# A change to a kernel

A Trainium2 kernel in Tile. Each change is traced through the code before it is run; then its result is given, and at the end why.

## The inputs

From the reference program:

~~~python
D_MODEL = 1024
BATCH = 1
SEQ = 256
DEPTH = 2
MLA_HEADS = 8
MLA_Q_RANK = 256
MLA_KV_RANK = 128
MLA_NOPE = 64
MLA_ROPE = 32
MLA_V = 64
MOBA_HEADS = 8
MOBA_HEAD_DIM = 64
MOBA_BLOCK = 256
MOBA_TOPK = 3
MOBA_Q_CHUNK = 32
RET_HEADS = 4
RET_QK_DIM = 64
RET_V_DIM = 128
RET_CHUNK = 128
RET_THETA = 10000.0
ROPE_THETA = 500000.0
PARTIAL_ROPE_DIV = 4
ATTN_Q_BLOCK = 128
D_FF = 4 * D_MODEL
NORM_EPS = 1e-6
GN_EPS = 1e-5
NEG_INF = -1e30
MOBA_W = MOBA_HEADS * MOBA_HEAD_DIM
RET_QK_W = RET_HEADS * RET_QK_DIM
RET_V_W = RET_HEADS * RET_V_DIM
MLA_OUT_W = MLA_HEADS * MLA_V
IN_SPLIT_SIZES = (MLA_Q_RANK, MLA_KV_RANK, MLA_ROPE,
                  MOBA_W, MOBA_W, MOBA_W,
                  RET_QK_W, RET_QK_W, RET_V_W, RET_V_W,
                  D_MODEL, D_MODEL, D_MODEL)
IN_COLS = sum(IN_SPLIT_SIZES)
IN_SPLIT_IDX = tuple(int(i) for i in np.cumsum(IN_SPLIT_SIZES)[:-1])
kernel_name = "hybrid_mla_moba_retention_block"
_drawn_inputs = setup_inputs
def setup_inputs(seed: int = 0) -> dict:
    key = jax.random.key(seed)
    ks = jax.random.split(key, 18)
    def dense(k, shape):
        return jax.random.normal(k, shape, jnp.float32) * (shape[-2] ** -0.5)
    def gain(k, shape):
        return 1.0 + 0.02 * jax.random.normal(k, shape, jnp.float32)
    L = DEPTH
    return {
        "x": jax.random.normal(ks[0], (BATCH, SEQ, D_MODEL), jnp.float32),
        "attn_norm": gain(ks[1], (L, D_MODEL)),
        "w_in": dense(ks[2], (L, D_MODEL, IN_COLS)),
        "mla_q_norm": gain(ks[3], (L, MLA_Q_RANK)),
        "mla_kv_norm": gain(ks[4], (L, MLA_KV_RANK)),
        "mla_w_q_up": dense(ks[5], (L, MLA_Q_RANK, MLA_HEADS * (MLA_NOPE + MLA_ROPE))),
        "mla_w_kv_up": dense(ks[6], (L, MLA_KV_RANK, MLA_HEADS * (MLA_NOPE + MLA_V))),
        "ret_gn_w": gain(ks[7], (L, RET_V_W)),
        "ret_gn_b": 0.02 * jax.random.normal(ks[8], (L, RET_V_W), jnp.float32),
        "w_branch_mla": dense(ks[9], (L, MLA_OUT_W, D_MODEL)),
        "w_branch_moba": dense(ks[10], (L, MOBA_W, D_MODEL)),
        "w_branch_ret": dense(ks[11], (L, RET_V_W, D_MODEL)),
        "w_out": dense(ks[12], (L, D_MODEL, D_MODEL)),
        "mlp_norm": gain(ks[13], (L, D_MODEL)),
        "w_mlp_up": dense(ks[14], (L, D_MODEL, D_FF)),
        "w_mlp_down": dense(ks[15], (L, D_FF, D_MODEL)),
        "final_norm": gain(ks[16], (D_MODEL,)),
    }
def setup_inputs(seed=0):
    import zlib
    import numpy as np
    out = dict(_drawn_inputs(seed))
    spreads = {}
    factors = {'attn_norm': 2.888,
     'mla_q_norm': 8.0,
     'mla_kv_norm': 8.0,
     'ret_gn_w': 6.8,
     'ret_gn_b': 7.147,
     'final_norm': 8.154,
     'mlp_norm': 5.223}
    for name, (base, spread) in spreads.items():
        noise = np.random.default_rng([zlib.crc32(name.encode()), seed]).standard_normal(out[name].shape)
        drawn = base * np.exp(spread * noise) if base else spread * noise
        out[name] = __import__('jax').numpy.asarray(drawn.astype(out[name].dtype))
    for name, factor in factors.items():
        out[name] = (out[name] * factor).astype(out[name].dtype)
    return out
~~~

## The kernel

This version passes the check below.

~~~python
from contextlib import ExitStack
import concourse.bass as bass
import concourse.tile as tile
from concourse import mybir
from concourse._compat import with_exitstack
F32 = mybir.dt.float32
F32R = mybir.dt.float32r
AF = mybir.ActivationFunctionType
ALU = mybir.AluOpType
AX = mybir.AxisListType
P = 128
D = 1024
S = 256
NT = S // P
L = 2
KD = D // P
DFF = 4096
NF = DFF // P
EPS = 1e-6
GN_EPS = 1e-5
NEG_INF = -1e30
MLA_H, MLA_QR, MLA_KVR, NOPE, ROPE, VD = 8, 256, 128, 64, 32, 64
QKD = NOPE + ROPE
MB_H, MB_D = 8, 64
RT_H, RT_K, RT_V = 4, 64, 128
C_MLA = range(0, 416)
C_MQ, C_MK, C_MV = range(416, 928), range(928, 1440), range(1440, 1952)
C_RQK, C_RV, C_RG = range(1952, 2464), range(2464, 2976), 2976
C_GMLA, C_GMOBA, C_GRET = 3488, 4512, 5536
C_QNOPE = [QKD * h + i for h in range(MLA_H) for i in range(NOPE)]
C_QROPE = [
    QKD * h + NOPE + 16 * half + i for p in range(0, MLA_H, 2) for half in range(2) for h in (p, p + 1) for i in range(16)
]
C_KV = [P * h + o + i for o in (0, NOPE) for h in range(MLA_H) for i in range(64)]
def weight_plan():
    plan = []
    def block(key, name, kt, cols, per):
        for j in range(0, kt, per):
            plan.append(((*key, j // per), name, (j, per), cols))
    def span(c, n):
        return range(c, c + n)
    for l in range(L):
        block((l, "b0"), "w_in", KD, C_MLA, 2)
        block((l, "mq"), "w_in", KD, C_MQ, 2)
        block((l, "mk"), "w_in", KD, C_MK, 2)
        block((l, "qrope"), "mla_w_q_up", 2, C_QROPE, 2)
        block((l, "qnope"), "mla_w_q_up", 2, C_QNOPE, 2)
        block((l, "kvup"), "mla_w_kv_up", 1, C_KV, 1)
        block((l, "mv"), "w_in", KD, C_MV, 2)
        for n in range(KD):
            block((l, "gmla", n), "w_in", KD, span(C_GMLA + P * n, P), KD)
        for n in range(KD):
            block((l, "gmoba", n), "w_in", KD, span(C_GMOBA + P * n, P), KD)
        for j in range(4):
            block((l, "bmla", j), "w_branch_mla", 4, span(2 * P * j, 2 * P), 4)
        block((l, "rqk"), "w_in", KD, C_RQK, 2)
        block((l, "rv"), "w_in", KD, C_RV, 2)
        for n in range(4):
            block((l, "rg", n), "w_in", KD, span(C_RG + P * n, P), KD)
        for j in range(4):
            block((l, "bmoba", j), "w_branch_moba", 4, span(2 * P * j, 2 * P), 4)
        for n in range(KD):
            block((l, "gret", n), "w_in", KD, span(C_GRET + P * n, P), KD)
        for j in range(4):
            block((l, "bret", j), "w_branch_ret", 4, span(2 * P * j, 2 * P), 4)
        for n in range(KD):
            block((l, "wout", n), "w_out", KD, span(P * n, P), KD)
        for f in range(NF + 1):
            if f < NF:
                block((l, "up", f), "w_mlp_up", KD, span(P * f, P), KD)
            if f > 0:
                plan.append(((l, "down", f - 1, 0), "w_mlp_down", (f - 1, 1), range(D)))
    at, offset = {}, 0
    for key, name, (j, n), cols in plan:
        at[key] = (offset, n, len(cols))
        offset += P * n * len(cols)
    return plan, at, offset
K_ID = 0
K_MASK = K_ID + P
K_DEC = K_MASK + 2 * P
K_COS_MLA = K_DEC + RT_H * 3 * P
K_SIN_MLA = K_COS_MLA + NT * 32
K_COS_MB = K_SIN_MLA + NT * 32
K_SIN_MB = K_COS_MB + NT * 8
K_COS_RT = K_SIN_MB + NT * 8
K_SIN_RT = K_COS_RT + NT * 32
K_END = K_SIN_RT + NT * 32
G_ATT, G_MLP, G_FIN = 0, L * KD, 2 * L * KD
G_CQ = G_FIN + KD
G_GN = G_CQ + L * 3
G_END = G_GN + L * 2 * RT_H
@with_exitstack
def trunk(ctx: ExitStack, tc: tile.TileContext, x, wts, consts, gains, out):
    nc = tc.nc
    _, where, _ = weight_plan()
    cp = ctx.enter_context(tc.tile_pool(name="cp", bufs=1))
    wp = ctx.enter_context(tc.tile_pool(name="wp", bufs=1))
    sb = ctx.enter_context(tc.tile_pool(name="sb", bufs=1))
    ps = ctx.enter_context(tc.tile_pool(name="ps", bufs=1, space=bass.MemoryType.PSUM))
    X = [cp.tile([P, 2, S], F32, name=f"x{i}") for i in range(KD // 2)]
    K = cp.tile([P, K_END], F32, name="K")
    G = cp.tile([P, G_END], F32, name="G")
    nc.scalar.dma_start(G, gains)
    ident = K[:, K_ID : K_ID + P]
    mask = K[:, K_MASK : K_MASK + 2 * P]
    neghalf = cp.tile([P, 8], F32, name="neghalf")
    nc.gpsimd.memset(neghalf, -0.5)
    ones = cp.tile([P, 8], F32, name="ones")
    nc.gpsimd.memset(ones, 1.0)
    zf = cp.tile([1, P], F32, name="zf")
    nc.gpsimd.memset(zf, 0.0)
    zero = cp.tile([1, P], F32R, name="zero")
    nc.vector.tensor_copy(zero, zf)
    krx = [cp.tile([P, P], F32, name=f"krx{t}") for t in range(NT)]
    for t in range(NT):
        nc.gpsimd.memset(krx[t], 0.0)
    def load_w(*key):
        offset, n, c = where[key]
        sz = n * c
        raw = wp.tile([P, 1024], F32, name="raw", bufs=4)
        nc.sync.dma_start(
            raw[:, :sz], bass.AP(tensor=wts.tensor, offset=wts.offset + offset, ap=[[sz, P], [1, sz]])
        )
        hi = wp.tile([P, 1024], F32R, name="whi", bufs=6)
        lo = wp.tile([P, 1024], F32R, name="wlo", bufs=6)
        nc.scalar.activation(hi[:, :sz], raw[:, :sz], AF.Copy)
        nc.vector.tensor_sub(lo[:, :sz], raw[:, :sz], hi[:, :sz].bitcast(F32))
        return (
            hi[:, :sz].rearrange("p (k c) -> p k c", k=n),
            lo[:, :sz].rearrange("p (k c) -> p k c", k=n),
        )
    def acc_tile(name="acc"):
        return ps.tile([P, 512], F32, name=name, tag="acc", bufs=4)
    def misc_tile(name="misc"):
        return ps.tile([P, 512], F32, name=name, tag="misc", bufs=4)
    def w2k(name):
        return sb.tile([P, 512], F32, name=name, tag="w2k", bufs=W2K)
    def t4(name):
        return sb.tile([P, 4, S], F32R, name=name, tag="t4", bufs=T4)
    def three(o, ah, al, bh, bl, start, stop):
        nc.tensor.matmul(o, ah, bh, start=start, stop=False)
        nc.tensor.matmul(o, ah, bl, start=False, stop=False)
        nc.tensor.matmul(o, al, bh, start=False, stop=stop)
    def gain(c):
        return G[:, c : c + 1]
    def halves(tile_):
        return tile_.rearrange("p (two s) -> p two s", two=2)
    def small(name):
        return sb.tile([P, 8], F32, name=name, tag="st", bufs=12)
    def split(src, hi, lo, scale):
        nc.scalar.activation(hi, src, AF.Copy, scale=scale)
        nc.vector.scalar_tensor_tensor(lo, src, scale, hi.bitcast(F32), op0=ALU.mult, op1=ALU.subtract)
    def split_plain(src, hi, lo):
        nc.scalar.activation(hi, src, AF.Copy)
        nc.vector.tensor_sub(lo, src, hi.bitcast(F32))
    def chunk(n):
        return X[n // 2][:, n % 2, :]
    class Normed:
        def __init__(self, g0):
            self.g0 = g0
            self.hi = [t4(f"xh{i}") for i in range(2)]
            self.lo = [t4(f"xl{i}") for i in range(2)]
            self.sum = sb.tile([P, S], F32, name="sqsum", bufs=1)
        def take(self, n):
            x_n = chunk(n)
            split(x_n, self.hi[n // 4][:, n % 4, :], self.lo[n // 4][:, n % 4, :], gain(self.g0 + n))
            if n == 0:
                nc.gpsimd.tensor_mul(self.sum, x_n, x_n)
            else:
                sq = sb.tile([P, S], F32, name="xsq", bufs=2)
                nc.gpsimd.tensor_mul(sq, x_n, x_n)
                nc.gpsimd.tensor_add(self.sum, self.sum, sq)
        def k(self, k):
            return self.hi[k // 4][:, k % 4, :], self.lo[k // 4][:, k % 4, :]
        def stats(self):
            pt = misc_tile("pss")
            for t in range(NT):
                nc.tensor.matmul(pt[:, t : t + 1], self.sum[:, P * t : P * t + P], ones[:, 0:1], start=True, stop=True)
            self.r = inv_rms(pt)
            self.col = [self.r[:, t : t + 1] for t in range(NT)]
        def stats_row(self):
            pb = along_free(self.r)
            self.row = sb.tile([P, S], F32, name="rrow", bufs=2)
            nc.scalar.activation(self.row, pb, AF.Copy)
    def inv_rms(pt):
        v = small("ms")
        nc.vector.tensor_scalar(v[:, 0:NT], pt[:, 0:NT], 1.0 / D, EPS, op0=ALU.mult, op1=ALU.add)
        nc.gpsimd.tensor_tensor(v[:, NT : 2 * NT], v[:, 0:NT], neghalf[:, 0:NT], op=ALU.pow)
        return v[:, NT : 2 * NT]
    def along_free(r):
        pb = misc_tile("prb")
        for t in range(NT):
            nc.tensor.transpose(pb[:, P * t : P * t + P], r[:, t : t + 1].to_broadcast([P, P]), ident)
        return pb[:, 0:S]
    def project(l, key, xn, n, done=None, before=None):
        accs = []
        def unit(j):
            if j == 0:
                accs.extend(acc_tile() for _ in range(NT))
            if before:
                before(j)
            wh, wl = load_w(l, key, j)
            for kk in range(2):
                k = 2 * j + kk
                ah, al = xn.k(k)
                for t in range(NT):
                    sl = slice(P * t, P * t + P)
                    three(accs[t][:, :n], ah[:, sl], al[:, sl], wh[:, kk, :], wl[:, kk, :], k == 0, k == KD - 1)
            if j == 3:
                done(accs)
        for j in range(KD // 2):
            prog.append(((key, j), lambda j=j: unit(j)))
    def project_t(l, key, n, xn, o):
        wh, wl = load_w(l, key, n, 0)
        for k in range(KD):
            xh, xl = xn.k(k)
            three(o, wh[:, k, :], wl[:, k, :], xh, xl, k == 0, k == KD - 1)
    def rope(xv, c0, s0, t, n, h, w=None):
        w = w or n
        cos = K[:, c0 + t * w : c0 + t * w + n][:, None, None, :].to_broadcast([P, h, 2, n])
        sin = K[:, s0 + t * w : s0 + t * w + n][:, None, None, :].to_broadcast([P, h, 2, n])
        a = sb.tile([P, 512], F32, name="ropea", bufs=1)
        b = sb.tile([P, 512], F32, name="ropeb", bufs=1)
        av = a[:, : 2 * h * n].rearrange("p (h two n) -> p h two n", h=h, two=2)
        bv = b[:, : 2 * h * n].rearrange("p (h two n) -> p h two n", h=h, two=2)
        nc.vector.tensor_mul(av, xv, cos)
        nc.vector.tensor_mul(bv, xv, sin)
        nc.vector.tensor_sub(xv[:, :, 0, :], av[:, :, 0, :], bv[:, :, 1, :])
        nc.vector.tensor_add(xv[:, :, 1, :], av[:, :, 1, :], bv[:, :, 0, :])
    def attention_head(o, qT, kT, vs, scale):
        got = {}
        def scores():
            s_ps = misc_tile("ps_s")
            q, k = qT(), kT()
            nc.tensor.matmul(s_ps[:, 0:P], q[:, 0:P], k[:, 0:P], start=True, stop=True)
            nc.tensor.matmul(s_ps[:, P : 3 * P], q[:, P:S], k[:, 0:S], start=True, stop=True)
            p = sb.tile([P, 3 * P], F32, name="prob", bufs=3)
            m = small("smx")
            nc.vector.tensor_tensor_reduce(
                p[:, 0:P], s_ps[:, 0:P], mask[:, P : 2 * P], 1.0, NEG_INF, ALU.add, ALU.max, m[:, 0:1]
            )
            nc.vector.tensor_tensor_reduce(
                p[:, P : 3 * P], s_ps[:, P : 3 * P], mask, 1.0, NEG_INF, ALU.add, ALU.max, m[:, 1:2]
            )
            nc.vector.tensor_scalar(m[:, 2:4], m[:, 0:2], -scale, None, op0=ALU.mult)
            spans = ((0, P), (P, 3 * P))
            for i, (a, b) in enumerate(spans):
                nc.scalar.activation(
                    p[:, a:b], p[:, a:b], AF.Exp, bias=m[:, 2 + i : 3 + i], scale=scale, accum_out=m[:, 4 + i : 5 + i]
                )
            nc.vector.reciprocal(m[:, 6:8], m[:, 4:6])
            for i, (a, b) in enumerate(spans):
                nc.vector.tensor_scalar(p[:, a:b], p[:, a:b], m[:, 6 + i : 7 + i], None, op0=ALU.mult)
            got["p"] = p
        def turn():
            pt = misc_tile("ps_pt")
            for i, src in enumerate((0, P, 2 * P)):
                nc.tensor.transpose(pt[:, P * i : P * i + P], got["p"][:, src : src + P], ident)
            pT = sb.tile([P, 3 * P], F32, name="probT", bufs=2)
            nc.scalar.activation(pT, pt[:, : 3 * P], AF.Copy)
            got["pT"] = pT
        def values():
            dst, v, pT = o(), vs(), got["pT"]
            nc.tensor.matmul(dst, v[0], pT[:, 0:S], start=True, stop=False)
            nc.tensor.matmul(dst[:, P:S], v[1], pT[:, S : 3 * P], start=False, stop=True)
        return scores, turn, values
    def attention(oT, qT, kT, vs, scale, first):
        o_ps = {}
        def o_of(h):
            if h % 2 == 0:
                o_ps[h // 2] = misc_tile("po")
            return o_ps[h // 2][64 * (h % 2) : 64 * (h % 2) + 64, 0:S]
        def out(h):
            i = h // 2
            split_plain(o_ps[i][:, 0:S], oT[0][:, i, :], oT[1][:, i, :])
        for h in range(8):
            steps = attention_head(
                lambda h=h: o_of(h), lambda h=h: qT(h), lambda h=h: kT(h), lambda h=h: vs(h), scale
            )
            for lag, step in zip((0, 2, 3), steps):
                at(first + h + lag, step)
            if h % 2:
                at(first + h + 3, lambda h=h: out(h))
    def gates(l, key, xn):
        th = []
        acc = []
        def unit(n):
            if n % 2 == 0:
                acc.append(acc_tile())
            project_t(l, key, n, xn, acc[-1][:, S * (n % 2) : S * (n % 2) + S])
            if n % 2:
                z = w2k("th")
                nc.vector.tensor_mul(halves(z), halves(acc[-1]), xn.row[:, None, :].to_broadcast([P, 2, S]))
                nc.scalar.activation(z, z, AF.Tanh, scale=0.5)
                th.append(z)
        for n in range(KD):
            prog.append(((key, n), lambda n=n: unit(n)))
        return th
    def branch(l, key, oT, th, merged, mT=None):
        def unit(j):
            acc = acc_tile()
            wh, wl = load_w(l, key, j, 0)
            for i in range(2):
                cs = slice(P * i, P * i + P)
                for k in range(4):
                    three(
                        acc[:, S * i : S * i + S], wh[:, k, cs], wl[:, k, cs], oT[0][:, k, :], oT[1][:, k, :], k == 0, k == 3
                    )
            if len(merged) <= j:
                m = w2k("merged")
                merged.append(m)
                nc.vector.scalar_tensor_tensor(m, th[j], 1.0, acc, op0=ALU.add, op1=ALU.mult)
            else:
                nc.vector.scalar_tensor_tensor(th[j], th[j], 1.0, acc, op0=ALU.add, op1=ALU.mult)
                nc.vector.tensor_add(merged[j], merged[j], th[j])
            if mT is not None:
                if not mT:
                    mT.extend(([t4("mTh0"), t4("mTh1")], [t4("mTl0"), t4("mTl1")]))
                hi, lo = (o[j // 2][:, 2 * (j % 2) : 2 * (j % 2) + 2, :].rearrange("p k s -> p (k s)") for o in mT)
                split_plain(merged[j], hi, lo)
        for j in range(4):
            prog.append(((key, j), lambda j=j: unit(j)))
    prog, steps = [], {}
    def at(slot, step):
        steps.setdefault(slot, []).append(step)
    def slot(key, j):
        return [k for k, _ in prog].index((key, j))
    def run():
        for i, (_, unit) in enumerate(prog):
            unit()
            for step in steps.get(i, ()):
                step()
        prog.clear()
        steps.clear()
    def layer(l, xn, before):
        c0 = []
        c, mla, mqkv, rqkv = {}, {}, {}, {}
        def b0_done(accs):
            if l == 0:
                nc.sync.dma_start(K, consts)
            xn.stats()
            for t in range(NT):
                ct = w2k("c0")
                c0.append(ct)
                nc.scalar.activation(ct[:, :416], accs[t][:, :416], AF.Copy, scale=xn.col[t])
                m = small("ssc")
                junk = sb.tile([P, S], F32, name="junk", tag="xsq", bufs=2)
                nc.scalar.activation(junk, ct[:, 0:MLA_QR], AF.Square, accum_out=m[:, 0:1])
                nc.scalar.activation(junk[:, :MLA_KVR], ct[:, MLA_QR : MLA_QR + MLA_KVR], AF.Square, accum_out=m[:, 1:2])
                nc.vector.tensor_scalar(m[:, 2:3], m[:, 0:1], 1.0 / MLA_QR, EPS, op0=ALU.mult, op1=ALU.add)
                nc.vector.tensor_scalar(m[:, 3:4], m[:, 1:2], 1.0 / MLA_KVR, EPS, op0=ALU.mult, op1=ALU.add)
                nc.gpsimd.tensor_tensor(m[:, 4:6], m[:, 2:4], neghalf[:, 0:2], op=ALU.pow)
                nc.vector.tensor_scalar(ct[:, 0:MLA_QR], ct[:, 0:MLA_QR], m[:, 4:5], None, op0=ALU.mult)
                kv = ct[:, MLA_QR : MLA_QR + MLA_KVR]
                nc.vector.tensor_scalar(kv, kv, m[:, 5:6], None, op0=ALU.mult)
                kr = ct[:, 384:416].rearrange("p (h two n) -> p h two n", h=1, two=2)
                rope(kr, K_COS_MLA, K_SIN_MLA, t, 16, 1, 32)
                for i in range(2):
                    dst = krx[t][:, 64 * (1 - i) : 64 * (1 - i) + 64].rearrange("p (two n) -> p two n", two=2)
                    nc.vector.tensor_copy(dst[:, :, 16 * i : 16 * i + 16], kr[:, 0, :, :])
        project(l, "b0", xn, 416, b0_done, before)
        def moba_done(key):
            def done(accs):
                dst = mqkv[key] = [w2k(key) for _ in range(NT)]
                for t in range(NT):
                    nc.scalar.activation(dst[t], accs[t], AF.Copy, scale=xn.col[t])
                    if key != "mv":
                        xv = dst[t].rearrange("p (h d) -> p h d", h=MB_H)[:, :, 0:16]
                        rope(xv.rearrange("p h (two n) -> p h two n", two=2), K_COS_MB, K_SIN_MB, t, 8, MB_H)
            return done
        project(l, "mq", xn, 512, moba_done("mq"))
        at(slot("mq", 1), xn.stats_row)
        project(l, "mk", xn, 512, moba_done("mk"))
        def c_turn():
            c["h"], c["l"] = t4("cTh"), t4("cTl")
            mla["Q"] = sb.tile([P, MLA_H, S], F32, name="Q", bufs=1)
            KK = mla["K"] = sb.tile([P, MLA_H, S], F32, name="KK", bufs=1)
            mla["v"] = [w2k("vml") for _ in range(NT)]
            pts = [misc_tile("pct") for _ in range(2)]
            for k in range(3):
                pt = pts[k // 2][:, (k % 2) * S : (k % 2) * S + S]
                for t in range(NT):
                    nc.tensor.transpose(pt[:, P * t : P * t + P], c0[t][:, P * k : P * k + P], ident)
            pkr = pts[1][:, S : 2 * S]
            for t in range(NT):
                nc.tensor.transpose(pkr[:, P * t : P * t + P], krx[t], ident)
            for k in range(3):
                pt = pts[k // 2][:, (k % 2) * S : (k % 2) * S + S]
                split(pt, c["h"][:, k, :], c["l"][:, k, :], gain(G_CQ + 3 * l + k))
            krT = sb.tile([P, S], F32, name="krT", bufs=1)
            nc.scalar.activation(krT, pkr, AF.Copy)
            nc.vector.tensor_copy(KK[0:64, 1::2, :], krT[0:64, None, :].to_broadcast([64, 4, S]))
            nc.vector.tensor_copy(KK[64:P, 0::2, :], krT[64:P, None, :].to_broadcast([64, 4, S]))
        at(slot("mk", 1), c_turn)
        def nope(dst, w, ks):
            for b in range(2):
                acc = acc_tile()
                for i in range(2):
                    cs = slice(P * (2 * b + i), P * (2 * b + i) + P)
                    for j, k in enumerate(ks):
                        three(
                            acc[:, S * i : S * i + S], w[0][:, j, cs], w[1][:, j, cs], c["h"][:, k, :], c["l"][:, k, :],
                            j == 0, j == len(ks) - 1,
                        )
                nc.scalar.activation(dst[0:64, 4 * b : 4 * b + 4 : 2, :], halves(acc)[0:64], AF.Copy)
                nc.scalar.activation(dst[64:P, 4 * b + 1 : 4 * b + 4 : 2, :], halves(acc)[64:P], AF.Copy)
        def qrope():
            wh, wl = load_w(l, "qrope", 0)
            qr = mla["qr"] = halves(w2k("qr"))
            for t in range(NT):
                acc = acc_tile()
                sl = slice(P * t, P * t + P)
                for k in range(2):
                    three(acc[:, :S], c["h"][:, k, sl], c["l"][:, k, sl], wh[:, k, :], wl[:, k, :], k == 0, k == 1)
                nc.scalar.activation(qr[:, t, :], acc[:, :S], AF.Copy)
                rope(qr[:, t, :].rearrange("p (h two n) -> p h two n", h=4, two=2), K_COS_MLA, K_SIN_MLA, t, 32, 4)
        def qnope():
            nope(mla["Q"], load_w(l, "qnope", 0), (0, 1))
        def kvup():
            wh, wl = load_w(l, "kvup", 0)
            nope(mla["K"], (wh[:, :, 0:512], wl[:, :, 0:512]), (2,))
            for t in range(NT):
                acc = acc_tile()
                sl = slice(P * t, P * t + P)
                three(acc, c["h"][:, 2, sl], c["l"][:, 2, sl], wh[:, 0, 512:1024], wl[:, 0, 512:1024], True, True)
                nc.scalar.activation(mla["v"][t], acc, AF.Copy)
        def qr_turn():
            pq = misc_tile("pqr")
            for i in range(2):
                for t in range(NT):
                    nc.tensor.transpose(
                        pq[:, (2 * i + t) * P : (2 * i + t + 1) * P], mla["qr"][:, t, P * i : P * i + P], ident
                    )
            for b in range(2):
                src = halves(pq)[64 * b : 64 * b + 64]
                nc.vector.tensor_copy(mla["Q"][64:P, 2 * b :: 4, :], src)
                nc.vector.tensor_copy(mla["Q"][0:64, 2 * b + 1 :: 4, :], src)
        prog.append((("qrope", 0), qrope))
        prog.append((("qnope", 0), qnope))
        prog.append((("kvup", 0), kvup))
        project(l, "mv", xn, 512, moba_done("mv"))
        at(slot("mv", 0), qr_turn)
        omlaT, omobaT, oretT = [], [], []
        th_mla = gates(l, "gmla", xn)
        first = slot("mv", 1)
        at(first, lambda: omlaT.extend((t4("omlah"), t4("omlal"))))
        attention(
            omlaT, lambda h: mla["Q"][:, h, :], lambda h: mla["K"][:, h, :],
            lambda h: [v[:, VD * h : VD * h + VD] for v in mla["v"]], QKD**-0.5, first,
        )
        th_moba = gates(l, "gmoba", xn)
        merged, mT = [], []
        branch(l, "bmla", omlaT, th_mla, merged)
        first = slot("gmla", 6)
        at(first, lambda: omobaT.extend((t4("omobah"), t4("omobal"))))
        qkT = {}
        def moba_turn(i):
            pt = misc_tile("pqk")
            for a, key in enumerate(("mq", "mk")):
                for t in range(NT):
                    nc.tensor.transpose(
                        pt[:, (2 * a + t) * P : (2 * a + t + 1) * P], mqkv[key][t][:, P * i : P * i + P], ident
                    )
            qkT[i] = sb.tile([P, 2, S], F32, name="mobaT", tag="qkT", bufs=3)
            nc.vector.tensor_copy(qkT[i].rearrange("p j s -> p (j s)"), pt)
        for i in range(4):
            at(first + 2 * i - 1, lambda i=i: moba_turn(i))
        attention(
            omobaT,
            lambda h: qkT[h // 2][64 * (h % 2) : 64 * (h % 2) + 64, 0, :],
            lambda h: qkT[h // 2][64 * (h % 2) : 64 * (h % 2) + 64, 1, :],
            lambda h: [v[:, 64 * h : 64 * h + 64] for v in mqkv["mv"]], MB_D**-0.5, first,
        )
        def ret_done(key):
            def done(accs):
                dst = rqkv[key] = [w2k(key) for _ in range(NT)]
                for t in range(NT):
                    nc.scalar.activation(dst[t], accs[t], AF.Copy, scale=xn.col[t])
                    if key == "rqk":
                        xv = dst[t].rearrange("p (h two n) -> p h two n", h=2 * RT_H, two=2)
                        rope(xv, K_COS_RT, K_SIN_RT, t, 32, 2 * RT_H)
            return done
        rT, or_ps, aT, rg, oret = [], [], {}, [], []
        def ret_turn(a):
            pt = misc_tile("prt")
            for i in range(2):
                for t in range(NT):
                    nc.tensor.transpose(
                        pt[:, (2 * i + t) * P : (2 * i + t + 1) * P],
                        rqkv["rqk"][t][:, 256 * a + P * i : 256 * a + P * i + P], ident,
                    )
            dst = sb.tile([P, 2, S], F32, name="retT", tag="qkT", bufs=3)
            nc.vector.tensor_copy(dst.rearrange("p j s -> p (j s)"), pt)
            rT.append(dst)
        def ret_scores(h):
            i, pb = h // 2, 64 * (h % 2)
            qT, kT = rT[0][pb : pb + 64, i, :], rT[1][pb : pb + 64, i, :]
            s_ps = misc_tile("ps_r")
            nc.tensor.matmul(s_ps[:, 0:S], kT[:, 0:P], qT, start=True, stop=True)
            nc.tensor.matmul(s_ps[:, S : 3 * P], kT[:, P:S], qT[:, P:S], start=True, stop=True)
            aT[h] = sb.tile([P, 3 * P], F32, name="retA", tag="prob", bufs=3)
            nc.vector.tensor_mul(aT[h], s_ps[:, : 3 * P], K[:, K_DEC + 384 * h : K_DEC + 384 * h + 384])
        def ret_values(h):
            if h == 0:
                or_ps.extend(misc_tile("por") for _ in range(NT))
            rv, cs = rqkv["rv"], slice(RT_V * h, RT_V * h + RT_V)
            nc.tensor.matmul(or_ps[0][:, cs], aT[h][:, 0:P], rv[0][:, cs], start=True, stop=True)
            nc.tensor.matmul(or_ps[1][:, cs], aT[h][:, P:S], rv[0][:, cs], start=True, stop=False)
            nc.tensor.matmul(or_ps[1][:, cs], aT[h][:, S : 3 * P], rv[1][:, cs], start=False, stop=True)
        def group_norm():
            for t in range(NT):
                o = w2k("oret")
                oret.append(o)
                st = sb.tile([P, RT_H, 6], F32, name="gst", bufs=2)
                mv = sb.tile([P, RT_H, 2], F32, name="gmv", bufs=2)
                ve = small("gve")
                for h in range(RT_H):
                    nc.vector.bn_stats(st[:, h, :], or_ps[t][:, RT_V * h : RT_V * h + RT_V])
                    nc.vector.bn_aggr(mv[:, h, :], st[:, h, :])
                nc.vector.tensor_scalar(ve[:, 0:RT_H], mv[:, :, 1], GN_EPS, None, op0=ALU.add)
                nc.gpsimd.tensor_tensor(ve[:, RT_H : 2 * RT_H], ve[:, 0:RT_H], neghalf[:, 0:RT_H], op=ALU.pow)
                for h in range(RT_H):
                    cs = slice(RT_V * h, RT_V * h + RT_V)
                    nc.vector.tensor_scalar(
                        o[:, cs], or_ps[t][:, cs], mv[:, h, 0:1], ve[:, RT_H + h : RT_H + h + 1],
                        op0=ALU.subtract, op1=ALU.mult,
                    )
        def oret_turn(i):
            if i == 0:
                oretT.extend((t4("oreth"), t4("oretl")))
            pt = misc_tile("pot")
            y = w2k("oy")
            for kk in range(2):
                k = 2 * i + kk
                cs = slice(S * kk, S * kk + S)
                for t in range(NT):
                    nc.tensor.transpose(
                        pt[:, (2 * kk + t) * P : (2 * kk + t + 1) * P], oret[t][:, P * k : P * k + P], ident
                    )
                g = G_GN + 2 * RT_H * l + k
                nc.vector.tensor_scalar(y[:, cs], pt[:, cs], gain(g), gain(g + RT_H), op0=ALU.mult, op1=ALU.add)
            nc.vector.scalar_tensor_tensor(y, y, 0.5, rg[i], op0=ALU.mult, op1=ALU.mult)
            split_plain(y, *(o[:, 2 * i : 2 * i + 2, :].rearrange("p k s -> p (k s)") for o in oretT))
        project(l, "rqk", xn, 512, ret_done("rqk"))
        project(l, "rv", xn, 512, ret_done("rv"))
        rg_acc = []
        def rg_unit(n):
            if n % 2 == 0:
                rg_acc.append(acc_tile())
            acc = rg_acc[-1]
            project_t(l, "rg", n, xn, acc[:, S * (n % 2) : S * (n % 2) + S])
            if n % 2:
                z, th = w2k("rg"), w2k("tg")
                nc.vector.tensor_mul(halves(z), halves(acc), xn.row[:, None, :].to_broadcast([P, 2, S]))
                nc.scalar.activation(th, z, AF.Tanh, scale=0.5)
                nc.vector.scalar_tensor_tensor(z, th, 1.0, z, op0=ALU.add, op1=ALU.mult)
                rg.append(z)
        for n in range(RT_H):
            prog.append((("rg", n), lambda n=n: rg_unit(n)))
        branch(l, "bmoba", omobaT, th_moba, merged)
        th_ret = gates(l, "gret", xn)
        branch(l, "bret", oretT, th_ret, merged, mT)
        for a in range(2):
            at(slot("rv", 1 + a), lambda a=a: ret_turn(a))
        for h in range(RT_H):
            at(slot("rg", 0) + h, lambda h=h: ret_scores(h))
            at(slot("rg", 1) + h, lambda h=h: ret_values(h))
        at(slot("bmoba", 1), group_norm)
        for i in range(2):
            at(slot("gret", 0) + i, lambda i=i: oret_turn(i))
        xm = []
        def out_part(w, acc, ks):
            for k in ks:
                mh, ml = (o[k // 4][:, k % 4, :] for o in mT)
                three(acc[:, :S], w[0][:, k, :], w[1][:, k, :], mh, ml, k == 0, k == KD - 1)
        def out_done(n, acc):
            nc.vector.scalar_tensor_tensor(chunk(n), acc[:, :S], 0.5, chunk(n), op0=ALU.mult, op1=ALU.add)
            xm[0].take(n)
        def wout(n):
            w, acc = load_w(l, "wout", n, 0), acc_tile()
            out_part(w, acc, range(KD))
            out_done(n, acc)
        def wout_first():
            xm.append(Normed(G_MLP + KD * l))
            two = [(load_w(l, "wout", n, 0), acc_tile()) for n in range(2)]
            for ks in (range(6), range(6, KD)):
                for w, acc in two:
                    out_part(w, acc, ks)
            for n in range(2):
                out_done(n, two[n][1])
        prog.append((("wout", 0), wout_first))
        for n in range(2, KD):
            prog.append((("wout", n), lambda n=n: wout(n)))
        run()
        xm = xm[0]
        accs = [acc_tile() for _ in range(4)]
        def up(f):
            u = misc_tile("pup")
            project_t(l, "up", f, xm, u[:, 0:S])
            if f == 0:
                xm.stats()
                xm.stats_row()
            r = sb.tile([P, S], F32, name="relu", bufs=2)
            nc.vector.scalar_tensor_tensor(r, u[:, 0:S], 0.0, xm.row, op0=ALU.max, op1=ALU.mult)
            s = sb.tile([P, S], F32, name="sq", bufs=2)
            nc.scalar.activation(s, r, AF.Square)
            hi = sb.tile([P, S], F32R, name="sqh", bufs=LAST + 1)
            lo = sb.tile([P, S], F32R, name="sql", bufs=LAST + 1)
            split_plain(s, hi, lo)
            return hi, lo
        def down(w, h2, n, stop):
            cs = slice(P * n, P * n + P)
            o = accs[n // 2][:, S * (n % 2) : S * (n % 2) + S]
            three(o, w[0][:, 0, cs], w[1][:, 0, cs], *h2, False, stop and n % 2 == 1)
        h2 = {}
        for f in range(NF):
            h2[f] = up(f)
            if f == 1:
                for a in accs:
                    nc.tensor.matmul(a, zero, zero[:, 0:1].to_broadcast([1, 512]), start=True, stop=False)
            if 0 < f < NF - LAST + 1:
                w = load_w(l, "down", f - 1, 0)
                for n in range(KD):
                    down(w, h2[f - 1], n, False)
        ws = [load_w(l, "down", f, 0) for f in range(NF - LAST, NF)]
        last = l == L - 1
        xn = None if last else Normed(G_ATT + KD * (l + 1))
        pt = [misc_tile("pfs") for _ in range(NT)] if last else None
        for n in range(KD):
            for i in range(LAST):
                down(ws[i], h2[NF - LAST + i], n, i == LAST - 1)
            if n % 2 == 0:
                continue
            for m in (n - 1, n):
                nc.vector.tensor_add(chunk(m), chunk(m), accs[n // 2][:, S * (m % 2) : S * (m % 2) + S])
                if not last:
                    xn.take(m)
                else:
                    sq = sb.tile([P, S], F32, name="fsq", tag="xsq", bufs=2)
                    nc.scalar.activation(sq, chunk(m), AF.Square)
                    for t in range(NT):
                        nc.tensor.matmul(
                            pt[t][:, 0:1], sq[:, P * t : P * t + P], ones[:, 0:1], start=m == 0, stop=m == KD - 1
                        )
        return xn or pt
    def first_x(j):
        nc.sync.dma_start(X[j], x[:, 2 * j : 2 * j + 2, :])
        for n in (2 * j, 2 * j + 1):
            xn.take(n)
    xn = Normed(G_ATT)
    for l in range(L):
        xn = layer(l, xn, first_x if l == 0 else None)
    v = small("msf")
    for t in range(NT):
        nc.vector.tensor_scalar(v[:, t : t + 1], xn[t][:, 0:1], 1.0 / D, EPS, op0=ALU.mult, op1=ALU.add)
    nc.gpsimd.tensor_tensor(v[:, NT : 2 * NT], v[:, 0:NT], neghalf[:, 0:NT], op=ALU.pow)
    row = along_free(v[:, NT : 2 * NT])
    for n in range(KD):
        if n % 2 == 0:
            y = halves(w2k("y"))
        nc.vector.scalar_tensor_tensor(y[:, n % 2, :], chunk(n), gain(G_FIN + n), row, op0=ALU.mult, op1=ALU.mult)
        if n % 2:
            nc.sync.dma_start(out[:, n - 1 : n + 1, :], y)
W2K = 17
T4 = 9
LAST = 2
def constants():
    import numpy as np
    f = np.float32
    K = np.zeros((P, K_END), f)
    i = np.arange(P)
    K[:, K_ID : K_ID + P] = np.eye(P, dtype=f)
    K[:, K_MASK + P : K_MASK + 2 * P] = np.where(i[None, :] <= i[:, None], 0.0, NEG_INF)
    for h in range(RT_H):
        lg = np.log(1.0 - 2.0 ** (-5.0 - h))
        diff = np.arange(S)[None, :] - i[:, None]
        dec = np.where(diff >= 0, np.exp(lg * np.maximum(diff, 0)), 0.0) * RT_K**-0.5
        K[:, K_DEC + 384 * h : K_DEC + 384 * h + S] = dec
        K[:, K_DEC + 384 * h + S : K_DEC + 384 * h + 384] = dec[:, :P]
    for c, s, dim, theta in (
        (K_COS_MLA, K_SIN_MLA, ROPE, 500000.0),
        (K_COS_MB, K_SIN_MB, MB_D // 4, 500000.0),
        (K_COS_RT, K_SIN_RT, RT_K, 10000.0),
    ):
        n = dim // 2
        inv = f(1.0) / (f(theta) ** (np.arange(0, dim, 2, dtype=f) / f(dim)))
        ang = np.arange(S, dtype=f)[:, None] * inv[None, :].astype(f)
        two = 2 if c == K_COS_MLA else 1
        w = two * n
        for t in range(NT):
            K[:, c + t * w : c + t * w + w] = np.tile(np.cos(ang[P * t : P * t + P]), two)
            K[:, s + t * w : s + t * w + w] = np.tile(np.sin(ang[P * t : P * t + P]), two)
    return K
def kernel(**inputs):
    import numpy as np
    import concourse.bacc as bacc
    from concourse.bass_utils import run_bass_kernel_spmd as run
    a = {k: np.ascontiguousarray(v) for k, v in inputs.items()}
    assert a["x"].shape == (1, S, D) and a["w_in"].shape == (L, D, 6560)
    plan, _, total = weight_plan()
    wts = np.empty(total, np.float32)
    at = 0
    for key, name, (j, n), cols in plan:
        w = a[name][key[0]][P * j : P * (j + n)]
        w = w[:, cols.start : cols.stop] if isinstance(cols, range) else w[:, cols]
        u = w.reshape(n, P, len(cols)).transpose(1, 0, 2)
        wts[at : at + u.size] = u.reshape(-1)
        at += u.size
    gains = np.empty((P, G_END), np.float32)
    for l in range(L):
        gains[:, G_ATT + KD * l : G_ATT + KD * l + KD] = a["attn_norm"][l].reshape(KD, P).T
        gains[:, G_MLP + KD * l : G_MLP + KD * l + KD] = a["mlp_norm"][l].reshape(KD, P).T
        gains[:, G_CQ + 3 * l : G_CQ + 3 * l + 2] = a["mla_q_norm"][l].reshape(2, P).T
        gains[:, G_CQ + 3 * l + 2] = a["mla_kv_norm"][l]
        for i, name in enumerate(("ret_gn_w", "ret_gn_b")):
            c = G_GN + (2 * l + i) * RT_H
            gains[:, c : c + RT_H] = a[name][l].reshape(RT_H, P).T
    gains[:, G_FIN : G_FIN + KD] = a["final_norm"].reshape(KD, P).T
    arrays = {
        "x": np.ascontiguousarray(a["x"].reshape(S, KD, P).transpose(2, 1, 0)),
        "wts": wts,
        "consts": constants(),
        "gains": gains,
    }
    nc = bacc.Bacc("TRN2", target_bir_lowering=False, num_devices=1)
    args = [nc.dram_tensor(n, v.shape, mybir.dt.from_np(v.dtype), kind="ExternalInput").ap() for n, v in arrays.items()]
    args.append(nc.dram_tensor("y", (P, KD, S), F32, kind="ExternalOutput").ap())
    with tile.TileContext(nc, schedule_with_timeline_sim=True) as tc:
        trunk(tc, *args)
    r = run(nc, [arrays], core_ids=[0])
    return np.ascontiguousarray(r.results[0]["y"].transpose(2, 1, 0)).reshape(1, S, D)
~~~

## The check

Each version is built for the chip and then run in the instruction-level simulator with its race detector on. The run must end, and the outputs must be finite and agree with the reference within bounds. A version can fail by a data race, a semaphore race, a deadlock, NaN or inf, wrong values, a read of memory that it has not written, or a refusal by the build. The simulator fills memory that was never written with NaN and refuses most reads of bytes that still belong to an earlier tile. Tile gives a tile its slot at its first write; tiles of one tag take their slots in the order in which the code first writes them, while other ready work may be reordered; a deadlock over slots is found when the kernel is built.

## Change 1, to the kernel above

~~~diff
--- before.py
+++ after.py
@@ -16,6 +16,7 @@
 KD = D // P
 DFF = 4096
 NF = DFF // P
+LAG = 2
 EPS = 1e-6
 GN_EPS = 1e-5
 NEG_INF = -1e30
@@ -32,6 +33,8 @@
     QKD * h + NOPE + 16 * half + i for p in range(0, MLA_H, 2) for half in range(2) for h in (p, p + 1) for i in range(16)
 ]
 C_KV = [P * h + o + i for o in (0, NOPE) for h in range(MLA_H) for i in range(64)]
+def per_b0(l):
+    return 2 if l else 1
 def weight_plan():
     plan = []
     def block(key, name, kt, cols, per):
@@ -40,7 +43,7 @@
     def span(c, n):
         return range(c, c + n)
     for l in range(L):
-        block((l, "b0"), "w_in", KD, C_MLA, 2)
+        block((l, "b0"), "w_in", KD, C_MLA, per_b0(l))
         block((l, "mq"), "w_in", KD, C_MQ, 2)
         block((l, "mk"), "w_in", KD, C_MK, 2)
         block((l, "qrope"), "mla_w_q_up", 2, C_QROPE, 2)
@@ -65,11 +68,11 @@
             block((l, "bret", j), "w_branch_ret", 4, span(2 * P * j, 2 * P), 4)
         for n in range(KD):
             block((l, "wout", n), "w_out", KD, span(P * n, P), KD)
-        for f in range(NF + 1):
+        for f in range(NF + LAG):
             if f < NF:
                 block((l, "up", f), "w_mlp_up", KD, span(P * f, P), KD)
-            if f > 0:
-                plan.append(((l, "down", f - 1, 0), "w_mlp_down", (f - 1, 1), range(D)))
+            if f >= LAG:
+                plan.append(((l, "down", f - LAG, 0), "w_mlp_down", (f - LAG, 1), range(D)))
     at, offset = {}, 0
     for key, name, (j, n), cols in plan:
         at[key] = (offset, n, len(cols))
@@ -77,14 +80,14 @@
     return plan, at, offset
 K_ID = 0
 K_MASK = K_ID + P
-K_DEC = K_MASK + 2 * P
-K_COS_MLA = K_DEC + RT_H * 3 * P
+K_COS_MLA = K_MASK + 2 * P
 K_SIN_MLA = K_COS_MLA + NT * 32
 K_COS_MB = K_SIN_MLA + NT * 32
 K_SIN_MB = K_COS_MB + NT * 8
 K_COS_RT = K_SIN_MB + NT * 8
 K_SIN_RT = K_COS_RT + NT * 32
-K_END = K_SIN_RT + NT * 32
+K_DEC = K_SIN_RT + NT * 32
+K_END = K_DEC + RT_H * 3 * P
 G_ATT, G_MLP, G_FIN = 0, L * KD, 2 * L * KD
 G_CQ = G_FIN + KD
 G_GN = G_CQ + L * 3
@@ -98,7 +101,8 @@
     sb = ctx.enter_context(tc.tile_pool(name="sb", bufs=1))
     ps = ctx.enter_context(tc.tile_pool(name="ps", bufs=1, space=bass.MemoryType.PSUM))
     X = [cp.tile([P, 2, S], F32, name=f"x{i}") for i in range(KD // 2)]
-    K = cp.tile([P, K_END], F32, name="K")
+    K = cp.tile([P, K_DEC], F32, name="K")
+    DEC = cp.tile([P, K_END - K_DEC], F32, name="DEC")
     G = cp.tile([P, G_END], F32, name="G")
     nc.scalar.dma_start(G, gains)
     ident = K[:, K_ID : K_ID + P]
@@ -194,21 +198,22 @@
         return pb[:, 0:S]
     def project(l, key, xn, n, done=None, before=None):
         accs = []
+        per = where[l, key, 0][1]
         def unit(j):
             if j == 0:
                 accs.extend(acc_tile() for _ in range(NT))
             if before:
                 before(j)
             wh, wl = load_w(l, key, j)
-            for kk in range(2):
-                k = 2 * j + kk
+            for kk in range(per):
+                k = per * j + kk
                 ah, al = xn.k(k)
                 for t in range(NT):
                     sl = slice(P * t, P * t + P)
                     three(accs[t][:, :n], ah[:, sl], al[:, sl], wh[:, kk, :], wl[:, kk, :], k == 0, k == KD - 1)
-            if j == 3:
+            if per * (j + 1) == KD:
                 done(accs)
-        for j in range(KD // 2):
+        for j in range(KD // per):
             prog.append(((key, j), lambda j=j: unit(j)))
     def project_t(l, key, n, xn, o):
         wh, wl = load_w(l, key, n, 0)
@@ -320,6 +325,11 @@
                 split_plain(merged[j], hi, lo)
         for j in range(4):
             prog.append(((key, j), lambda j=j: unit(j)))
+    warm = cp.tile([1, 8], F32, name="warm")
+    nc.scalar.activation(warm, zf[:, 0:8], AF.Exp)
+    pw = misc_tile("warm")
+    for i in range(WARM):
+        nc.tensor.matmul(pw, zero, zero[:, 0:1].to_broadcast([1, 512]), start=True, stop=True)
     prog, steps = [], {}
     def at(slot, step):
         steps.setdefault(slot, []).append(step)
@@ -336,8 +346,6 @@
         c0 = []
         c, mla, mqkv, rqkv = {}, {}, {}, {}
         def b0_done(accs):
-            if l == 0:
-                nc.sync.dma_start(K, consts)
             xn.stats()
             for t in range(NT):
                 ct = w2k("c0")
@@ -370,6 +378,9 @@
             return done
         project(l, "mq", xn, 512, moba_done("mq"))
         at(slot("mq", 1), xn.stats_row)
+        if l == 0:
+            at(slot("mq", 0), lambda: nc.sync.dma_start(K, consts[:, :K_DEC]))
+            at(slot("mq", 3), lambda: nc.sync.dma_start(DEC, consts[:, K_DEC:]))
         project(l, "mk", xn, 512, moba_done("mk"))
         def c_turn():
             c["h"], c["l"] = t4("cTh"), t4("cTl")
@@ -408,7 +419,7 @@
             wh, wl = load_w(l, "qrope", 0)
             qr = mla["qr"] = halves(w2k("qr"))
             for t in range(NT):
-                acc = acc_tile()
+                acc = misc_tile()
                 sl = slice(P * t, P * t + P)
                 for k in range(2):
                     three(acc[:, :S], c["h"][:, k, sl], c["l"][:, k, sl], wh[:, k, :], wl[:, k, :], k == 0, k == 1)
@@ -499,7 +510,7 @@
             nc.tensor.matmul(s_ps[:, 0:S], kT[:, 0:P], qT, start=True, stop=True)
             nc.tensor.matmul(s_ps[:, S : 3 * P], kT[:, P:S], qT[:, P:S], start=True, stop=True)
             aT[h] = sb.tile([P, 3 * P], F32, name="retA", tag="prob", bufs=3)
-            nc.vector.tensor_mul(aT[h], s_ps[:, : 3 * P], K[:, K_DEC + 384 * h : K_DEC + 384 * h + 384])
+            nc.vector.tensor_mul(aT[h], s_ps[:, : 3 * P], DEC[:, 384 * h : 384 * h + 384])
         def ret_values(h):
             if h == 0:
                 or_ps.extend(misc_tile("por") for _ in range(NT))
@@ -597,15 +608,14 @@
         def up(f):
             u = misc_tile("pup")
             project_t(l, "up", f, xm, u[:, 0:S])
-            if f == 0:
-                xm.stats()
-                xm.stats_row()
+            return u
+        def squared_relu(u):
             r = sb.tile([P, S], F32, name="relu", bufs=2)
             nc.vector.scalar_tensor_tensor(r, u[:, 0:S], 0.0, xm.row, op0=ALU.max, op1=ALU.mult)
             s = sb.tile([P, S], F32, name="sq", bufs=2)
             nc.scalar.activation(s, r, AF.Square)
-            hi = sb.tile([P, S], F32R, name="sqh", bufs=LAST + 1)
-            lo = sb.tile([P, S], F32R, name="sql", bufs=LAST + 1)
+            hi = sb.tile([P, S], F32R, name="sqh", bufs=LAG + 2)
+            lo = sb.tile([P, S], F32R, name="sql", bufs=LAG + 2)
             split_plain(s, hi, lo)
             return hi, lo
         def down(w, h2, n, stop):
@@ -613,40 +623,43 @@
             o = accs[n // 2][:, S * (n % 2) : S * (n % 2) + S]
             three(o, w[0][:, 0, cs], w[1][:, 0, cs], *h2, False, stop and n % 2 == 1)
         h2 = {}
+        first = [up(f) for f in range(LAG)]
+        xm.stats()
+        xm.stats_row()
+        for a in accs:
+            nc.tensor.matmul(a, zero, zero[:, 0:1].to_broadcast([1, 512]), start=True, stop=False)
         for f in range(NF):
-            h2[f] = up(f)
-            if f == 1:
-                for a in accs:
-                    nc.tensor.matmul(a, zero, zero[:, 0:1].to_broadcast([1, 512]), start=True, stop=False)
-            if 0 < f < NF - LAST + 1:
-                w = load_w(l, "down", f - 1, 0)
+            h2[f] = squared_relu(first[f] if f < LAG else up(f))
+            if f >= LAG:
+                w = load_w(l, "down", f - LAG, 0)
                 for n in range(KD):
-                    down(w, h2[f - 1], n, False)
-        ws = [load_w(l, "down", f, 0) for f in range(NF - LAST, NF)]
+                    down(w, h2[f - LAG], n, False)
+        ws = [load_w(l, "down", f, 0) for f in range(NF - LAG, NF)]
         last = l == L - 1
         xn = None if last else Normed(G_ATT + KD * (l + 1))
         pt = [misc_tile("pfs") for _ in range(NT)] if last else None
         for n in range(KD):
-            for i in range(LAST):
-                down(ws[i], h2[NF - LAST + i], n, i == LAST - 1)
+            for i in range(LAG):
+                down(ws[i], h2[NF - LAG + i], n, i == LAG - 1)
             if n % 2 == 0:
                 continue
             for m in (n - 1, n):
                 nc.vector.tensor_add(chunk(m), chunk(m), accs[n // 2][:, S * (m % 2) : S * (m % 2) + S])
                 if not last:
                     xn.take(m)
-                else:
-                    sq = sb.tile([P, S], F32, name="fsq", tag="xsq", bufs=2)
-                    nc.scalar.activation(sq, chunk(m), AF.Square)
+            if last:
+                sq = halves(w2k("fsq"))
+                nc.scalar.activation(sq, X[n // 2], AF.Square)
+                for m in (n - 1, n):
                     for t in range(NT):
                         nc.tensor.matmul(
-                            pt[t][:, 0:1], sq[:, P * t : P * t + P], ones[:, 0:1], start=m == 0, stop=m == KD - 1
+                            pt[t][:, 0:1], sq[:, m % 2, P * t : P * t + P], ones[:, 0:1], start=m == 0, stop=m == KD - 1
                         )
+                    nc.scalar.activation(chunk(m), chunk(m), AF.Copy, scale=gain(G_FIN + m))
         return xn or pt
-    def first_x(j):
-        nc.sync.dma_start(X[j], x[:, 2 * j : 2 * j + 2, :])
-        for n in (2 * j, 2 * j + 1):
-            xn.take(n)
+    def first_x(n):
+        nc.sync.dma_start(chunk(n), x[:, n, :])
+        xn.take(n)
     xn = Normed(G_ATT)
     for l in range(L):
         xn = layer(l, xn, first_x if l == 0 else None)
@@ -655,15 +668,16 @@
         nc.vector.tensor_scalar(v[:, t : t + 1], xn[t][:, 0:1], 1.0 / D, EPS, op0=ALU.mult, op1=ALU.add)
     nc.gpsimd.tensor_tensor(v[:, NT : 2 * NT], v[:, 0:NT], neghalf[:, 0:NT], op=ALU.pow)
     row = along_free(v[:, NT : 2 * NT])
-    for n in range(KD):
-        if n % 2 == 0:
-            y = halves(w2k("y"))
-        nc.vector.scalar_tensor_tensor(y[:, n % 2, :], chunk(n), gain(G_FIN + n), row, op0=ALU.mult, op1=ALU.mult)
-        if n % 2:
-            nc.sync.dma_start(out[:, n - 1 : n + 1, :], y)
+    row_sb = sb.tile([P, S], F32, name="rrow", bufs=2)
+    nc.scalar.activation(row_sb, row, AF.Copy)
+    for i in (3, 0, 1, 2):
+        y = halves(w2k("y"))
+        eng, r = (nc.gpsimd, row_sb) if i == 3 else (nc.vector, row)
+        eng.tensor_mul(y, X[i], r[:, None, :].to_broadcast([P, 2, S]))
+        nc.sync.dma_start(out[:, 2 * i : 2 * i + 2, :], y)
 W2K = 17
+WARM = 9
 T4 = 9
-LAST = 2
 def constants():
     import numpy as np
     f = np.float32
~~~

### Trace

1. Hunks in order.
- `LAG = 2` and `per_b0(l)`: new names.
- `weight_plan`: layer 0 `b0` is cut into 8 single-k blocks; the `down` blocks trail by LAG.
- Constants: `K_DEC` moves behind the rope tables; `K` becomes `[P, K_DEC]` and a new tile `DEC` holds the decays.
- `project`: the trip count follows `per`.
- Warm-up: tile `warm`, misc-tag tile `pw`, and WARM matmuls.
- `b0_done`: loses `nc.sync.dma_start(K, consts)`. The K and DEC loads go to the slots of `mq` units 0 and 3.
- `qrope`: its accumulator moves to tag misc.
- `ret_scores`: reads `DEC`.
- MLP: `up` returns its PSUM tile, `squared_relu` is new, and `sqh`/`sql` get 4 slots. The zero matmuls and the stats move ahead of the loop.
- Tail: `fsq` goes to tag w2k, and `chunk(m)` is scaled in place by the final gain.
- `first_x` takes one chunk.
- Output: GpSimd multiplies pair 3, and the row is copied to SBUF.

2. Weight plan. For l=0, `block(..., per=1)` gives keys (0,"b0",0..7), each with n=1 and 416 columns. `project` reads `per = where[l, key, 0][1]`, which is 1, so there are eight units with k = j. At j=7, `per * (j + 1) == KD` holds and `done` runs. For l=1, per=2 gives four units, with `done` at j=3. The `down` keys run f-2 for f=2..33, so 0..31 are all present. `load_w` takes offsets from the same table that the host packs by, so packing and reading agree.

3. `first_x(n)`, with n=0..7 from `before(j)`: `chunk(n)` is the `[P, S]` half of `X[n // 2]` and `x[:, n, :]` matches it. `xn.take(n)` follows the DMA in the code. Every half is written before its `split`, so all eight loads are covered.

4. Constant layout. `K_COS_MLA` is 384, then SIN_MLA 448, COS_MB 512, SIN_MB 528, COS_RT 544, SIN_RT 608, and `K_DEC` 672. `K_END` is 672+1536 = 2208. `constants()` fills by these names, so the columns of `consts[:, :K_DEC]` and `consts[:, K_DEC:]` match tiles K (672 wide) and DEC (1536 wide). `DEC[:, 384 * h : ...]` ends at 1536 for h=3, in bounds.

5. Who writes K, and when? The only write left is `at(slot("mq", 0), lambda: nc.sync.dma_start(K, consts[:, :K_DEC]))`. `run()` executes `unit()` and then `steps.get(i)`. For layer 0, `prog` is b0 at indices 0..7, then mq at 8..11. The K load is therefore emitted after unit 8.

6. Who reads K first? At index 7, unit("b0",7) calls `done(accs)` directly, inside the unit. `b0_done` runs `xn.stats()`, which uses `ones` and not `ident`. Then for t=0 it reaches `rope(kr, K_COS_MLA, K_SIN_MLA, t, 16, 1, 32)`. That reads `K[:, 384:400]` in `nc.vector.tensor_mul(av, xv, cos)` and `K[:, 448:464]` for sin; t=1 reads from 416 and 480. These four multiplies are emitted at index 7, one whole unit before the load at index 8.

7. Could anything close this? Could Tile move the load ahead of the rope? Dependencies come from the access history in code order. The read comes first, so the later DMA write is a write-after-read that must wait for the rope; no read-after-write edge exists. Could other code have written K? The preamble memsets `neghalf`, `ones`, `zf` and `krx` and loads `G`; nothing else names K. Before the change the removed line in `b0_done` stood ahead of the rope and was the writer. So the rope of layer 0 reads bytes of K that were never written, on every schedule. The other uses (`ident` in `stats_row` at mq 1, the rope of mq at unit 3) come after the load.

8. DEC: loaded after mq unit 3, first read in `ret_scores` at slot rg 0, much later in the code. That move closes.

9. Warm-up. `zero` is written by `tensor_copy` before, and `zf` by memset, so activation on `zf[:, 0:8]` has data. The nine matmuls each have `start=True` and write 512 columns of one bank. `pw` is never read and its slot is released after the last one. `WARM` is a module global set before the call.

10. misc slots. In `qrope` each accumulator is copied out at once, and the `pct` tiles are already drained in `c_turn`. In the MLP opening `pup`, `pup`, `pss` and `prb` make exactly four. `pss` and `prb` are consumed without needing a fifth slot before `squared_relu` frees the first. No cycle forms there.

11. The lagged loop. At f=2, `h2[2]` is made and `h2[0]` read; live are h2[0..2], three of four slots. At f=31 `down` takes 29; the closing part uses 30 and 31 with `ws` of two loads. The zero matmuls with start=True precede the `down` matmuls, so each bank opens once and accumulates afterwards. The `stop` flag falls on odd n with i=1.

12. Space, in bytes per partition. cp: X 8192, K 2688, DEC 6144, G 256, small tiles and warm 2144, total 19424. wp: 16384+49152 = 65536. sb: w2k 34816, t4 36864, sqh and sql 8192, Q and KK 16384, the remainder 28800, total 125056. The sum is 210016 against about 208 KiB (224 KiB less the 16 KiB descriptor scratch, as the Trainium skill's page on SBUF gives), so about 2,800 remain.

13. Tail. The square of `X[n // 2]` is emitted before the in-place scale, a tracked write-after-read, so the sums use unscaled data. GpSimd multiplies `X[3]` by `row_sb`, all in SBUF; its engine page bars only PSUM. VectorE reads one PSUM operand, `row`. Gain times chunk times row matches the old product.

14. Weighing. The moves in steps 2 to 4 and 8 to 13 hold. The K load stands behind its first reader in the code, with nothing ordering it ahead; this is certain and occurs early in layer 0. The read itself is refused, or met as never-written bytes, before any NaN could reach the output. The forecast is a read of unwritten memory, at the rope multiplies in `b0_done`.

Verdict before the run: it reads memory that it has not written, or goes out of bounds (chance of passing: 3 in 100).

### Result

The version read memory that it had not written, or went out of bounds.

~~~text
RuntimeError: Attempt to read data for sbuf tensor K_71 (id: 10) accessed memory that's uninitialized
~~~

## Trying a fix

Steps 5 to 7 found it: the message's `K_71` is the tile `K`, read uninitialized by layer 0's `rope` in `b0_done`; the 71 and id 10 are labels. The load must precede unit 7; slot `("b0", 6)` keeps it split from `DEC` and outside `b0_done`.

~~~diff
--- before.py
+++ after.py
@@ -380,5 +380,5 @@
         at(slot("mq", 1), xn.stats_row)
         if l == 0:
-            at(slot("mq", 0), lambda: nc.sync.dma_start(K, consts[:, :K_DEC]))
+            at(slot("b0", 6), lambda: nc.sync.dma_start(K, consts[:, :K_DEC]))
             at(slot("mq", 3), lambda: nc.sync.dma_start(DEC, consts[:, K_DEC:]))
         project(l, "mk", xn, 512, moba_done("mk"))
~~~

Layer 0 has eight `b0` units, so slot 6 exists and its step runs before unit 7 calls `b0_done`. All 672 columns of `K` are then written before the first `rope` and every use of `ident`; `DEC` still precedes `ret_scores`. No tile, slot or byte is added. What remains is a fault hidden so far, in the closing MLP loop. Passing is very likely. Chance of passing: 92 in 100.

The patched version passed the check.

The run confirms that the read of `K` was the only fault the check met; the patched version was not run on a chip. The patch cures it: `K` is filled before `rope` reads it. It gives up the late placement, since the load now stands in the code ahead of `b0` unit 7's weight load. The top of `b0_done`, under `if l == 0:`, would also serve, so the load need not precede all of unit 7, as the try said, but only the first `rope` inside it. The other hunks passed together and none is proven alone.

## Why change 1 failed

The deciding rule comes from the code and from how Tile orders work: dependencies follow the traced accesses in code order, so a write issued after a read becomes a write-after-read and cannot feed that read. Before the change, the load inside `b0_done` gave a read-after-write edge to the rope.

A chip would be harmed too (not run): the cosines and sines would be whatever SBUF held, spoiling the rotary keys of layer 0.

The trace in hindsight. Steps 5 to 7 decided it.

Step 7 is false where it says "nothing else names K": `ident`, `mask` and `rope` name it too, though none writes it, so its conclusion stands.

The other numbers recount correctly: offsets 384 to 672, `K_END` 2208, and 210016 bytes with about 2,800 left. The patched version keeps the parts that steps 2 to 4 and 8 to 13 cleared, so those doubts close for this check.

To carry over. When a load moves from inside a callback to a scheduled step, place the step and every reader on the unit order of `run()`: a callback invoked within a unit precedes that unit's steps and those of all later units.
